# A change to a kernel

A Trainium2 kernel in raw Bass. Each change is traced through the code before it is run; then its result is given, and at the end why.

## The inputs

From the reference program:

~~~python
D_MODEL = 2048
BATCH = 1
SEQ = 512
DEPTH = 1
DEC_BATCH = 8
DEC_SEQ = 8
PAST_LEN = 4096
PAGE_SIZE = 128
CONV_DIM = D_MODEL
CONV_WIDTH = 3
GLA_HEADS = 4
GLA_DK_TOT = D_MODEL // 2
GLA_DV_TOT = D_MODEL
GLA_DK = GLA_DK_TOT // GLA_HEADS
GLA_DV = GLA_DV_TOT // GLA_HEADS
GLA_RANK = 16
GLA_TAU = 16.0
GLA_CHUNK = 64
NORM_EPS = 1e-6
SPLITS = (D_MODEL, D_MODEL, CONV_DIM, CONV_DIM, CONV_DIM, CONV_DIM,
          GLA_DK_TOT, GLA_DK_TOT, GLA_DV_TOT, GLA_DV_TOT, GLA_RANK)
IN_WIDTH = 2 * D_MODEL + 4 * CONV_DIM + 2 * GLA_DK_TOT + 2 * GLA_DV_TOT + GLA_RANK
kernel_name = "hybrid_shortconv_gla_step"
_drawn_inputs = setup_inputs
def setup_inputs(seed: int = 0) -> dict:
    key = jax.random.key(seed)
    ks = jax.random.split(key, 16)
    f32 = jnp.float32
    x_prompt = jax.random.normal(ks[0], (BATCH, SEQ, D_MODEL), f32)
    x_sample = jax.random.normal(ks[1], (DEC_BATCH, DEC_SEQ, D_MODEL), f32)
    state_conv = jax.random.normal(ks[2], (DEPTH, DEC_BATCH, CONV_WIDTH - 1, CONV_DIM), f32)
    state_gla = 0.5 * jax.random.normal(ks[3], (DEPTH, DEC_BATCH, GLA_HEADS, GLA_DK, GLA_DV), f32)
    norm_g = 1.0 + 0.02 * jax.random.normal(ks[4], (DEPTH, D_MODEL), f32)
    w_in = jax.random.normal(ks[5], (DEPTH, D_MODEL, IN_WIDTH), f32) * D_MODEL ** -0.5
    conv_w = jax.random.normal(ks[6], (DEPTH, CONV_WIDTH, CONV_DIM), f32) * CONV_WIDTH ** -0.5
    w_alpha2 = jax.random.normal(ks[7], (DEPTH, GLA_RANK, GLA_DK_TOT), f32) * GLA_RANK ** -0.5
    b_alpha = 0.01 * jax.random.normal(ks[8], (DEPTH, GLA_DK_TOT), f32)
    gla_norm_g = 1.0 + 0.02 * jax.random.normal(ks[9], (DEPTH, GLA_DV), f32)
    w_branch_a = jax.random.normal(ks[10], (DEPTH, CONV_DIM, D_MODEL), f32) * CONV_DIM ** -0.5
    w_branch_b = jax.random.normal(ks[11], (DEPTH, GLA_DV_TOT, D_MODEL), f32) * GLA_DV_TOT ** -0.5
    w_out = jax.random.normal(ks[12], (DEPTH, D_MODEL, D_MODEL), f32) * D_MODEL ** -0.5
    final_norm_g = 1.0 + 0.02 * jax.random.normal(ks[13], (D_MODEL,), f32)
    return {"x_prompt": x_prompt, "x_sample": x_sample, "state_conv": state_conv,
            "state_gla": state_gla, "norm_g": norm_g, "w_in": w_in, "conv_w": conv_w,
            "w_alpha2": w_alpha2, "b_alpha": b_alpha, "gla_norm_g": gla_norm_g,
            "w_branch_a": w_branch_a, "w_branch_b": w_branch_b, "w_out": w_out,
            "final_norm_g": final_norm_g}
def setup_inputs(seed=0):
    import zlib
    import numpy as np
    out = dict(_drawn_inputs(seed))
    spreads = {}
    factors = {'b_alpha': 8.0, 'gla_norm_g': 8.0, 'final_norm_g': 2.773}
    for name, (base, spread) in spreads.items():
        noise = np.random.default_rng([zlib.crc32(name.encode()), seed]).standard_normal(out[name].shape)
        drawn = base * np.exp(spread * noise) if base else spread * noise
        out[name] = __import__('jax').numpy.asarray(drawn.astype(out[name].dtype))
    for name, factor in factors.items():
        out[name] = (out[name] * factor).astype(out[name].dtype)
    return out
~~~

## The kernel

This version passes the check below. Parts that the changes do not touch are left out, as marked.

~~~python
from contextlib import ExitStack
import concourse.bass as bass
from concourse import mybir
ALU = mybir.AluOpType
ACT = mybir.ActivationFunctionType
AX_X = mybir.AxisListType.X
F32 = mybir.dt.float32
F32R = mybir.dt.float32r
U8 = mybir.dt.uint8
P = 128
EPS = 1e-6
TAU = 16.0
LEVELS = [64, 32, 16, 8, 4, 2, 1]
NLEVEL = len(LEVELS) + 1
STEPS = (["q"] * 2 + ["k"] * 2 + ["v"] * 4 + ["conv_c", "conv_x", "conv_b", "conv_g"] * 4
         + ["gla_gate"] * 4 + ["gate_a"] * 4 + ["gate_b"] * 4)
NSTEP = len(STEPS)
LAST_READER = {"q": "act", "k": "act", "v": "act", "conv_c": "act", "gate_a": "act", "gate_b": "act",
               "conv_x": "dve", "conv_b": "dve", "conv_g": "dve", "gla_gate": "dve"}
def hybrid_kernel(nc, x_prompt, x_sample, state_conv, state_gla, norm_g, w_in, conv_w, w_alpha2,
                  b_alpha, gla_norm_g, w_branch_a, w_branch_b, w_out, final_norm_g,
                  const_f32,
                  y_prompt, y_sample, new_conv_prompt, new_gla_prompt, new_conv_sample, new_gla_sample):
    D = x_prompt.shape[2]
    TP = x_prompt.shape[1]
    NS, LS = x_sample.shape[0], x_sample.shape[1]
    TS = NS * LS
    T = TP + TS
    H, DK, DV = state_gla.shape[2:]
    RANK = w_alpha2.shape[1]
    KT = D // P
    NT = TP // P
    KK, VV = DK // P, DV // P
    CH = KT // H
    UNIT = KT * P
    XA_STEP = 3
    SCALED_BY_DVE, SCALED_BY_ACT = (0, 1, 2), (3, 4)
    HALF = T // 2
    LAST = T - P
    S0 = P - TS
    NB = NT + NS
    assert (KT, NT, KK, VV, CH, TS, RANK) == (16, 4, 2, 4, 4, 64, 16)
# ... lines 43 to 54 left out
    za_d = nc.dram_tensor("za_d", [KT, P, 2, T], F32R, kind="Internal").ap()
    zb_d = nc.dram_tensor("zb_d", [KT, P, 2, T], F32R, kind="Internal").ap()
    gate_d = nc.dram_tensor("gate_d", [2, KT, P, T], F32, kind="Internal").ap()
    ma_d = nc.dram_tensor("ma_d", [KT, P, T], F32, kind="Internal").ap()
    ctx = ExitStack()
    with ctx:
# ... lines 61 to 63 left out
        ctx.enter_context(nc.sbuf_tensor("arena", [P, arena_bytes // 4], F32))
        size = {F32: 4, F32R: 4, U8: 1}
        cursor = {"at": base}
        def put(name, shape, dt):
            t = nc.alloc_sbuf_tensor_at(name, shape, dt, offset=cursor["at"])
            n = size[dt]
            for s in shape[1:]:
                n *= s
            cursor["at"] += (n + 31) // 32 * 32
            return t
        raw = [put(f"raw{n}", [P, UNIT], F32) for n in range(2)]
        w_hi = [put(f"w_hi{n}", [P, UNIT], F32R) for n in range(2)]
        w_lo = [put(f"w_lo{n}", [P, UNIT], F32R) for n in range(2)]
        ident = put("ident", [P, P], F32)
# ... lines 78 to 85 left out
        act_y = put("act_y", [P, KT, 2, T], F32R)
# ... lines 87 to 96 left out
        vec_rows = put("vec_rows", [P, P], F32)
# ... lines 98 to 111 left out
        s_prompt = put("s_prompt", [P, KK, DV], F32)
        z_tile = put("z_tile", [P, 2, T], F32R)
        u_tile = put("u_tile", [P, TP + 2 + NS * (LS + 2)], F32)
        ssq = put("ssq", [P, P], F32)
        rstd = put("rstd", [P, P], F32)
        decay_end = put("decay_end", [P, KK, NB], F32)
        w2h = put("w2h", [RANK, DK], F32)
        conv_tail = put("conv_tail", [P, CH, 2 * NS + 2], F32)
        cursor["at"] = max(cursor["at"], staging_end)
        lr_t = put("lr_t", [P, T], F32)
        cvec = put("cvec", [P, 64], F32)
        conv_state = put("conv_state", [P, KT, 2 * NS], F32)
        masks = put("masks", [P, NLEVEL, P], U8)
# ... lines 125 to 128 left out
        acc = [ctx.enter_context(nc.psum_tensor(f"acc{n}", [P, 1024], F32)) for n in range(2)]
        bank = ctx.enter_context(nc.psum_tensor("bank", [P, 4, 512], F32))
        A0 = 512 - HALF
        cbal, cconv, cgla = 0, 8, 8 + 3 * KT
        NVEC = cgla + VV
        G4 = 4
        NXT = (NT + 1) * (KT // G4)
        S = {}
        def sem(name):
            S[name] = ctx.enter_context(nc.semaphore(name))
            return S[name]
        const_in, ident_in, g_in = sem("const_in"), sem("ident_in"), sem("g_in")
        x_in = [sem(f"x_in{n}") for n in range(NT + 1)]
        raw_in = [sem(f"raw_in{n}") for n in range(2)]
        lr_zero = sem("lr_zero")
        hi_ready, lo_ready, unit_done = sem("hi_ready"), sem("lo_ready"), sem("unit_done")
        act_freed, dve_freed = sem("act_freed"), sem("dve_freed")
        act_self, dve_self, passed = sem("act_self"), sem("dve_self"), sem("passed")
        sq_done, eps_set, rms_in, x_scaled, vec_t, vec_ready, cst_t, cst_ready = (
            sem(n) for n in ("sq_done", "eps_set", "rms_in", "x_scaled", "vec_t", "vec_ready", "cst_t", "cst_ready"))
        xt_done, h_hi, h_lo = sem("xt_done"), sem("h_hi"), sem("h_lo")
        w2_in, logits, abs_done, neg_part, soft_part, cum_ready = (
            sem(n) for n in ("w2_in", "logits", "abs_done", "neg_part", "soft_part", "cum_ready"))
        eb_ready, qe_ready, kd_diff, kd_exp, kd_ready, kd_turned, kd_saved = (
            sem(n) for n in ("eb_ready", "qe_ready", "kd_diff", "kd_exp", "kd_ready", "kd_turned", "kd_saved"))
        lvl_diff, lvl_exp, lvl_ready, gram_done, lvl_merged = (
            sem(n) for n in ("lvl_diff", "lvl_exp", "lvl_ready", "gram_done", "lvl_merged"))
        v_turned, v_saved = sem("v_turned"), sem("v_saved")
# ... lines 157 to 176 left out
        START = 1
        block = ctx.enter_context(nc.Block())
        U_BODY = 1
        U_A = U_BODY + H * NSTEP
        U_B = U_A + KT
        U_O = U_B + KT
        U_END = U_O + KT
        act_upto = [sum(LAST_READER.get(k) == "act" for k in STEPS[:s + 1]) for s in range(NSTEP)]
        dve_upto = [sum(LAST_READER.get(k) == "dve" for k in STEPS[:s + 1]) for s in range(NSTEP)]
        ACT_PER, DVE_PER = act_upto[-1], dve_upto[-1]
        ACT0 = 1
        def wait_turn(eng, s, value):
            eng.wait_ge(s, value)
            eng.sem_inc(passed, 1)
        def load_unit(sp, u, src, par):
            if not isinstance(u, int) or u >= 2:
                wait_turn(sp, lo_ready, u - 1 + START)
            k, c = src.shape[1], src.shape[2]
            sp.dma_start(raw[par][:, :].rearrange("p (k c) -> p k c", k=k), src).then_inc(raw_in[par], 16)
        def round_hi(act, u, par, turns):
            act.wait_ge(raw_in[par], 16 * turns)
            if not isinstance(u, int) or u >= 2:
                act.wait_ge(unit_done, u - 1 + START)
            nc.scalar.activation(w_hi[par][:, :], raw[par][:, :], ACT.Copy).then_inc(hi_ready, 1)
        def subtract_lo(dve, u, par):
            dve.wait_ge(hi_ready, u + 1)
            nc.vector.tensor_tensor(w_lo[par][:, :], raw[par][:, :], w_hi[par][:, :].bitcast(F32),
                                    ALU.subtract).then_inc(lo_ready, 1)
        PASSES = ((0, 0), (0, 1), (1, 0))
        def channel_unit(pe, u, par, x, last_tile=None):
            pe.wait_ge(lo_ready, u + 1 + START)
            out = acc[par]
            for k in range(KT):
                if last_tile and k == KT - 1:
                    pe.wait_ge(*last_tile)
                for n, (a, b) in enumerate(PASSES):
                    w = (w_hi, w_lo)[a][par][:, k * P:(k + 1) * P]
                    for j in range(2):
                        mm = nc.tensor.matmul(out[:, A0 + j * HALF:A0 + (j + 1) * HALF], w,
                                              x[:, k, b, j * HALF:(j + 1) * HALF],
                                              start=(k == 0 and n == 0), stop=(k == KT - 1 and n == 2))
            mm.then_inc(unit_done, 1)
        def par_of(s):
            return (U_BODY + s) % 2
        def turns_of(i, u_lit, per):
            return (per // 2) * i + (u_lit // 2 + 1)
        @block.sync
        def _(sp):
            sp.dma_start(ident[:, :], const_f32[:, 0:P]).then_inc(ident_in, 16)
            sp.dma_start(x_rows[:, 0, :], x_prompt[0, 0:P, :]).then_inc(x_in[0], 16)
            sp.dma_start(g_rows[:, :], norm_g[0].partition_broadcast(P)).then_inc(g_in, 16)
            for t in range(1, NT):
                sp.dma_start(x_rows[:, t, :], x_prompt[0, t * P:(t + 1) * P, :]).then_inc(x_in[t], 16)
            sp.dma_start(x_rows[0:TS, NT, :], xs_rows).then_inc(x_in[NT], 16)
            sp.wait_ge(lr_zero, 1)
            sp.dma_start(raw[0][:, :].rearrange("p (k c) -> p k c", k=KT)[:, :, 0:RANK],
                         w_in_k[:, :, c_lr:c_lr + RANK]).then_inc(raw_in[0], 16)
            def step_src(i, s):
                kind = STEPS[s]
                n = s - STEPS.index(kind)
                if kind in ("q", "k"):
                    c = (c_q if kind == "q" else c_k) + n * P + i * DK
                    return w_in_k[:, :, bass.ds(c, P)]
                if kind == "v":
                    return w_in_k[:, :, bass.ds(i * DV + (c_v + n * P), P)]
                if kind.startswith("conv"):
                    n //= 4
                c0 = {"conv_c": c_cc, "conv_x": c_cx, "conv_b": c_cb, "conv_g": c_cg,
                      "gla_gate": c_gg, "gate_a": c_ga, "gate_b": c_gb}[kind]
                return w_in_k[:, :, bass.ds(i * (CH * P) + (c0 + n * P), P)]
            with sp.Fori(0, H) as i:
                for s in range(NSTEP):
                    load_unit(sp, i * NSTEP + (U_BODY + s), step_src(i, s), par_of(s))
            for u0, w in ((U_A, w_a_k), (U_B, w_b_k), (U_O, w_o_k)):
                with sp.Fori(0, KT // 2) as i:
                    for n in range(2):
                        load_unit(sp, i * 2 + (u0 + n), w[:, :, bass.ds(i * (2 * P) + n * P, P)], (u0 + n) % 2)
            for t in SCALED_BY_DVE:
                sp.wait_ge(y_dve, SCALED_BY_DVE.index(t) + 1)
                sp.dma_start(y_prompt[0, t * P:(t + 1) * P, :], resid[:, t, :]).then_inc(y_out_sp, 16)
            sp.wait_ge(y_out_sp, 16 * len(SCALED_BY_DVE))
        @block.gpsimd
        def _(pool):
            nc.gpsimd.memset(raw[0][:, :], 0.0).then_inc(lr_zero, 1)
            pool.dma_start(vec_rows[cbal:cbal + 8, :], b_alpha[0].rearrange("(k p) -> k p", p=P)).then_inc(const_in, 16)
            pool.dma_start(vec_rows[cconv:cconv + 3 * KT, :],
                           conv_w[0].rearrange("j (k p) -> (j k) p", p=P)).then_inc(const_in, 16)
# ... lines 264 to 266 left out
            pool.dma_start(reset[:, :], const_f32[:, P:P + T]).then_inc(const_in, 16)
            pool.dma_start(seq_sel[:, :], const_f32[:, P + T:P + T + NS]).then_inc(const_in, 16)
            mask_stage = mix_tile[:, :, :].rearrange("p a t -> p (a t)")[:, 0:NLEVEL * P]
            pool.dma_start(mask_stage, const_f32[:, P + T + NS:P + T + NS + NLEVEL * P]).then_inc(const_in, 16)
            pool.wait_ge(const_in, 16 * 7)
            pool.wait_ge(xt_done, NXT)
            pool.wait_ge(vec_ready, 1)
            pool.wait_ge(cst_ready, 1)
            def head(i, last):
                pool.dma_start(w2h[:, :], w_alpha2[0, :, bass.ds(i * DK, DK)]).then_inc(w2_in, 16)
                def load_state(j):
                    if j >= 2:
                        wait_turn(pool, st_out[j % 2], i * (8 * NS) + 16 * (j // 2))
                    pool.dma_start(states[:, j % 2, :, :],
                                   state_gla[0, j, bass.ds(i, 1), :, :].rearrange("h (k p) v -> p (h k) v", p=P)
                                   ).then_inc(st_in[j % 2], 16)
                def wait_z(m):
                    step = STEPS.index("conv_g") + 4 * m if m < 4 else STEPS.index("gla_gate") + m - 4
                    wait_turn(pool, dve_freed, i * DVE_PER + dve_upto[step] + START)
                load_state(0)
                load_state(1)
                for j in range(NS):
                    wait_turn(pool, seq_upd, i * NS + (j + 1))
                    pool.dma_start(new_gla_sample[0, j, bass.ds(i, 1), :, :].rearrange("h (k p) v -> p (h k) v", p=P),
                                   states[:, j % 2, :, :]).then_inc(st_out[j % 2], 16)
                    if j + 2 < NS:
                        load_state(j + 2)
                    if j in (2, 6):
                        n = j // 4
                        wait_z(n)
                        pool.dma_start(za_d[bass.ds(i * CH + n, 1)].rearrange("k p h t -> p (k h) t"),
                                       z_tile[:, :, :]).then_inc(z_out, 16)
                for n in (2, 3):
                    wait_z(n)
                    pool.dma_start(za_d[bass.ds(i * CH + n, 1)].rearrange("k p h t -> p (k h) t"),
                                   z_tile[:, :, :]).then_inc(z_out, 16)
                    if n == 2:
                        wait_turn(pool, chunk_state, i * NT + NT)
                        pool.dma_start(new_gla_prompt[0, 0, bass.ds(i, 1), :, :].rearrange("h (k p) v -> p (h k) v", p=P),
                                       s_prompt[:, :, :]).then_inc(sp_out, 16)
                for n in range(4):
                    wait_z(4 + n)
                    pool.dma_start(zb_d[bass.ds(i * CH + n, 1)].rearrange("k p h t -> p (k h) t"),
                                   z_tile[:, :, :]).then_inc(z_out, 16)
                    if n == 0:
                        wait_turn(pool, tail_saved, i + 1)
                        pool.dma_start(new_conv_prompt[0, 0, :, bass.ds(i * (CH * P), CH * P)],
                                       mix_tile[0:2, 0, 0:CH * P]).then_inc(tail_out, 16)
                        pool.dma_start(new_conv_sample[0, :, :, bass.ds(i * (CH * P), CH * P)].rearrange("s r d -> (s r) d"),
                                       mix_tile[2:2 + 2 * NS, 0, 0:CH * P]).then_inc(tail_out, 16)
                for n in range(8):
                    wait_turn(pool, act_freed, i * ACT_PER + (ACT0 + act_upto[STEPS.index("gate_a") + n]) + START)
                    pool.dma_start(gate_d[n // 4, bass.ds(i * CH + n % 4, 1)].rearrange("k p t -> p (k t)"),
                                   gate_tile[:, n % 2, :]).then_inc(gate_out[n % 2], 16)
                    if n == 0:
                        wait_turn(pool, z_out, i * 128 + 128)
                        wait_turn(pool, sp_out, i * 16 + 16)
                        wait_turn(pool, tail_out, i * 32 + 32)
                        wait_turn(pool, st_out[0], i * (8 * NS) + 8 * NS)
                        wait_turn(pool, st_out[1], i * (8 * NS) + 8 * NS)
                    if last and XA_STEP * n < KT:
                        k0, k1 = XA_STEP * n, min(XA_STEP * (n + 1), KT)
                        pool.dma_start(act_x[:, k0:k1, :, :].rearrange("p k h t -> p k (h t)"),
                                       za_d[k0:k1].rearrange("k p h t -> p k (h t)")).then_inc(xa_in, 16)
                wait_turn(pool, gate_out[0], i * 64 + 64)
                wait_turn(pool, gate_out[1], i * 64 + 64)
# ... lines 333 to 353 left out
            def next_b(i, n):
                wait_turn(pool, mix_lo, i * 2 + (n + 1))
                pool.dma_start(mix_tile[:, n, :], ma_d[bass.ds(i * 2 + (n + 2), 1)].rearrange("k p t -> p (k t)")
                               ).then_inc(ma_in[n], 16)
                pool.dma_start(gate_tile[:, n, :], gate_d[1, bass.ds(i * 2 + (n + 2), 1)].rearrange("k p t -> p (k t)")
                               ).then_inc(gate_in[n], 16)
# ... lines 360 to 363 left out
            for t in range(NT):
                pool.dma_start(resid[:, t, :], x_prompt[0, t * P:(t + 1) * P, :]).then_inc(resid_in, 16)
            pool.dma_start(resid[0:S0, NT, :], x_prompt[0, LAST:TP, :]).then_inc(resid_in, 16)
            pool.dma_start(resid[S0:P, NT, :], xs_rows).then_inc(resid_in, 16)
            pool.dma_start(gfin[:, :], final_norm_g.partition_broadcast(P)).then_inc(resid_in, 16)
# ... lines 369 to 375 left out
        def queries(tokens, l):
            if l == len(LEVELS):
                return tokens
            B = LEVELS[l]
            return tokens.rearrange("p (c n) -> p c n", n=2 * B)[:, :, B:2 * B]
        def prompt_blocks(t, n):
            return t[:, :, 0:TP].rearrange("p k (c n) -> p k c n", n=n)
        def sample_blocks(t, n):
            return t[:, :, TP:T].rearrange("p k (c n) -> p k c n", n=n)
        @block.scalar
        def _(act):
            A = nc.scalar.activation
            act.sem_inc(act_freed, START)
            def row_root(t):
                n = P if t < NT else TS
                act.wait_ge(x_in[t], 16)
                if t:
                    act.wait_ge(sq_done, t)
                A(w_lo[1][0:n, :], x_rows[0:n, t, :], ACT.Square,
                  accum_out=stat[0:n, t:t + 1]).then_inc(sq_done, 1)
                act.wait_ge(sq_done, t + 1)
                A(stat[0:n, 16 + t:17 + t], stat[0:n, t:t + 1], ACT.Sqrt, bias=eps[0:n, :], scale=1.0 / D
                  ).then_inc(rms_in, 1)
            act.wait_ge(eps_set, 1)
            row_root(0)
            row_root(1)
            round_hi(act, 0, 0, 1)
            for t in range(NT + 1):
                if t + 2 <= NT:
                    row_root(t + 2)
                n = P if t < NT else TS
                for g in range(KT // G4):
                    act.wait_ge(xt_done, t * (KT // G4) + g + 1)
                    A(act_y[:, g * G4:(g + 1) * G4, 0, t * P:t * P + n],
                      acc[g // 2][:, g % 2 * 512:g % 2 * 512 + G4 * n].rearrange("p (k t) -> p k t", k=G4),
                      ACT.Copy).then_inc(h_hi, 1)
            round_hi(act, 1, 1, 1)
            act.wait_ge(unit_done, 1 + START)
            A(lr_t[:, 0:TP], bank[:, 2, :], ACT.Copy)
            A(lr_t[:, TP:T], bank[:, 3, 0:TS], ACT.Copy).then_inc(act_freed, 1)
            with act.Fori(0, H) as i:
                for s, kind in enumerate(STEPS):
                    n = s - STEPS.index(kind)
                    u1 = i * NSTEP + (U_BODY + s + 1)
                    round_hi(act, u1, par_of(s + 1), turns_of(i, U_BODY + s + 1, NSTEP))
                    par = par_of(s)
                    out = acc[par][:, A0:A0 + T]
                    act.wait_ge(unit_done, i * NSTEP + (U_BODY + s + 1) + START)
                    if kind == "q":
                        A(qk[:, 0, n, :], out, ACT.Copy, scale=DK ** -0.5).then_inc(act_freed, 1)
                    if kind == "k":
                        A(qk[:, 1, n, :], out, ACT.Copy).then_inc(act_freed, 1)
                    if kind == "v":
                        if n < 2:
                            act.wait_ge(dve_freed, i * DVE_PER + START)
                        else:
                            act.wait_ge(v_turned, i * VV + (n - 1))
                        A(mix_tile[:, n % 2, :], out, ACT.Copy).then_inc(act_freed, 1)
                    if kind in ("conv_c", "conv_g", "gla_gate"):
                        act.wait_ge(dve_freed, i * DVE_PER + dve_upto[s - 1] + START)
                    if s == 8:
                        act.wait_ge(v_turned, i * VV + (VV - 1))
                    if kind == "conv_c":
                        A(mix_tile[:, 0, :], out, ACT.Copy).then_inc(act_freed, 1)
                    if kind == "conv_g":
                        A(mix_tile[:, 0, :], out, ACT.Sigmoid).then_inc(cg_sig, 1)
                    if kind == "gla_gate":
                        A(mix_tile[:, 1, :], out, ACT.Sigmoid).then_inc(cg_sig, 1)
                    if kind in ("conv_g", "gla_gate"):
                        m = n // 4 if kind == "conv_g" else 4 + n
                        act.wait_ge(z_f32, i * 8 + (m + 1))
                        if m:
                            act.wait_ge(z_out, i * 128 + 16 * m)
                        A(z_tile[:, 0, :], mix_tile[:, 1, :], ACT.Copy).then_inc(z_hi, 1)
                    if kind in ("gate_a", "gate_b"):
                        m = n if kind == "gate_a" else 4 + n
                        if m >= 2:
                            act.wait_ge(gate_out[m % 2], i * 64 + 16 * (m // 2))
                        else:
                            act.wait_ge(w2_in, i * 16 + 16)
                        A(gate_tile[:, m % 2, :], out, ACT.Sigmoid).then_inc(act_freed, 1)
                    if s == 1:
                        act.wait_ge(logits, i + 1)
                        for kk in range(KK):
                            ap = bank[:, 2 * kk:2 * kk + 2, :].rearrange("p b c -> p (b c)")[:, A0:A0 + T]
                            ins = A(dec[:, kk, :], ap, ACT.Abs, bias=cvec[:, bass.ds(i * KK + (cbal + kk), 1)])
# ... lines 462 to 474 left out
                    if s == 4:
                        act.wait_ge(kd_turned, i + 1)
                        A(kd_rows[:, 0:NT, :], bank[:, 0:2, :], ACT.Copy)
                        A(kd_rows[S0:P, NT, :], bank[S0:P, 2, 0:DK], ACT.Copy).then_inc(kd_saved, 1)
                    if s == 8:
                        act.wait_ge(v_saved, i * VV + VV)
                        A(v2[S0:P, 0, :], v_rows[S0:P, NT, :], ACT.Copy)
                        A(v2[0:TS, 0, :], v_rows[S0:P, NT, :], ACT.Copy).then_inc(v2_hi, 1)
                    if 8 <= s < 8 + len(LEVELS):
                        l = s - 8
                        act.wait_ge(lvl_diff, i * len(LEVELS) + (l + 1))
                        for half, sign in ((0, -1), (1, 1)):
                            B = LEVELS[l]
# ... lines 488 to 492 left out
                    if s == 16:
                        act.wait_ge(seq_mm, i * NS + NS)
                        act.wait_ge(lvl_merged, i * NLEVEL + NLEVEL)
                        A(o_t[:, :, TP:T], bank[:, 2, 0:VV * TS].rearrange("p (v t) -> p v t", v=VV),
                          ACT.Copy).then_inc(inter_saved, 1)
                    if 17 <= s < 17 + NT:
                        c = s - 17
# ... lines 500 to 503 left out
                        A(dec[:, 0, 0:512].rearrange("p (v t) -> p v t", v=VV), ap, ACT.Square)
                        A(o_t[:, :, c * P:(c + 1) * P], ap, ACT.Copy).then_inc(chunk_sq, 1)
                    if 18 <= s <= 18 + NT:
                        c = s - 18
# ... lines 508 to 512 left out
                    if s == 24:
                        act.wait_ge(tail_turned, i + 1)
                        A(mix_tile[0:2 * NS + 2, 0, 0:CH * P], bank[0:2 * NS + 2, 0, :], ACT.Copy).then_inc(tail_saved, 1)
            with act.Fori(0, KT // 2) as i:
                for n in range(2):
                    u1 = U_A + n + 1
                    round_hi(act, i * 2 + u1, u1 % 2, turns_of(i, u1, 2))
            with act.Fori(0, KT // 2) as i:
                for n in range(2):
# ... lines 522 to 524 left out
                    A(act_x[:, bass.ds(i * 2 + n, 1), 0, :].rearrange("p k t -> p (k t)"), gate_tile[:, n, :],
                      ACT.Copy).then_inc(mix_hi, 1)
            def squares(m):
                act.wait_ge(out_sum, m + 1 + START)
                if not isinstance(m, int) or m >= 1:
                    act.wait_ge(squared, m)
                for t in range(NT + 1):
                    ins = A(mix_tile[:, :, :].rearrange("p a t -> p (a t)")[:, t * P:(t + 1) * P],
                            resid[:, t, bass.ds(m * P, P)], ACT.Square,
                            accum_out=parts[:, bass.ds(m * (NT + 1) + t, 1)])
                ins.then_inc(squared, 1)
            def out_tiles(i, first, last):
                for n in range(2):
                    u1 = U_O + n + 1
                    if not (last and n == 1):
                        round_hi(act, i * 2 + u1, u1 % 2, turns_of(i, u1, 2))
                    act.wait_ge(unit_done, i * 2 + u1 + START)
                    if not first:
                        act.wait_ge(out_turned, i * 2 + (n - 1))
                    A(gate_tile[:, n, :], acc[(U_O + n) % 2][:, A0:A0 + T], ACT.Copy).then_inc(act_freed, 1)
                    if not (first and n == 0):
                        squares(i * 2 + (n - 1))
# ... lines 547 to 555 left out
            for t in SCALED_BY_ACT:
                A(resid[:, t, :], resid[:, t, :], ACT.Copy, scale=stat[:, 24 + t:25 + t]).then_inc(y_act, 1)
        @block.tensor
        def _(pe):
            pe.sem_inc(unit_done, START)
            pe.wait_ge(ident_in, 16)
            def forget_code(t):
                n = P if t < NT else TS
                for k in range(KT):
                    for m, (a, b) in enumerate(PASSES):
                        mm = nc.tensor.matmul(bank[:, 2 + t // NT, t % NT * P:t % NT * P + n],
                                              (w_hi, w_lo)[a][0][:, k * P:(k + 1) * P],
                                              act_y[:, k, b, t * P:t * P + n],
                                              start=(k == 0 and m == 0), stop=(k == KT - 1 and m == 2))
                return mm
            for t in range(NT + 1):
                n = P if t < NT else TS
                pe.wait_ge(x_scaled, t + 1)
                for g in range(KT // G4):
                    if t:
# ... lines 576 to 581 left out
                    tr.then_inc(xt_done, 1)
                if t == 1:
                    pe.wait_ge(lo_ready, 1 + START)
                if t:
                    forget_code(t - 1)
            pe.wait_ge(const_in, 16 * 7)
            nc.tensor.transpose(bank[:, 0, 0:NVEC], vec_rows[0:NVEC, :], ident[0:NVEC, 0:NVEC]).then_inc(vec_t, 1)
            for k in range(KT):
                tr = nc.tensor.transpose(bank[:, 1, k * 2 * NS:(k + 1) * 2 * NS], conv_rows[:, k * P:(k + 1) * P],
                                         ident[0:2 * NS, 0:2 * NS])
            tr.then_inc(cst_t, 1)
            pe.wait_ge(h_lo, NXT)
            forget_code(NT).then_inc(unit_done, 1)
            with pe.Fori(0, H) as i:
                for s, kind in enumerate(STEPS):
# ... lines 597 to 602 left out
                    if LAST_READER[STEPS[k2]] == "act":
                        pe.wait_ge(act_freed, i * ACT_PER + (ACT0 + act_upto[k2] - back * ACT_PER) + START)
                    else:
                        pe.wait_ge(dve_freed, i * DVE_PER + (dve_upto[k2] - back * DVE_PER) + START)
                    channel_unit(pe, u, par, act_y)
                    if s == 1:
                        pe.wait_ge(w2_in, i * 16 + 16)
                        for kk in range(KK):
                            ap = bank[:, 2 * kk:2 * kk + 2, :].rearrange("p b c -> p (b c)")
                            for j in range(2):
                                mm = nc.tensor.matmul(ap[:, A0 + j * HALF:A0 + (j + 1) * HALF],
                                                      w2h[:, kk * P:(kk + 1) * P],
                                                      lr_t[0:RANK, j * HALF:(j + 1) * HALF], start=True, stop=True)
                        mm.then_inc(logits, 1)
                    if 5 <= s <= 8:
                        m = s - 5
                        pe.wait_ge(act_freed, i * ACT_PER + (ACT0 + act_upto[s - 1]) + START)
                        if m == 0:
                            pe.wait_ge(kd_saved, i + 1)
# ... lines 622 to 637 left out
                    if 9 <= s <= 16:
# ... lines 639 to 654 left out
                        for kk in range(KK):
                            for n2 in range(2):
                                mm = nc.tensor.matmul(bank[:, kk, :], kd_seq[:, j % 2, kk * P:(kk + 1) * P],
                                                      v2[:, n2, :], start=(n2 == 0), stop=(n2 == 1))
                        mm.then_inc(seq_mm, 1)
                        if l < len(LEVELS):
                            pe.wait_ge(lvl_ready, i * len(LEVELS) + (l + 1))
# ... lines 662 to 733 left out
            def turn_out(m, n, unordered):
                pe.wait_ge(act_freed, m + (ACT0 + H * ACT_PER + 1) + START)
                if unordered:
                    pe.wait_ge(out_sum, m - 1 + START)
                for c in range(NT + 1):
                    t0 = c * P if c < NT else LAST
                    b, o = 2 * n + c // 4, c % 4 * P
                    tr = nc.tensor.transpose(bank[:, b, o:o + P], gate_tile[:, n, t0:t0 + P], ident[:, :])
                tr.then_inc(out_turned, 1)
            def out_tiles(i, first):
                for n in range(2):
                    u = i * 2 + (U_O + n)
                    if first:
                        pe.wait_ge(dve_freed, H * DVE_PER + 2 * KT - 1 + n + START)
                        channel_unit(pe, u, (U_O + n) % 2, act_x, (mix_lo, KT))
                    else:
                        pe.wait_ge(act_freed, i * 2 + (ACT0 + H * ACT_PER + n - 1) + START)
                        channel_unit(pe, u, (U_O + n) % 2, act_x)
                    if not (first and n == 0):
                        turn_out(i * 2 + (n - 1), 1 - n, not first)
# ... lines 754 to 758 left out
        def _(dve):
            V = nc.vector
            for sm in (lo_ready, dve_freed, out_sum):
                dve.sem_inc(sm, START)
            V.memset(eps[:, :], EPS).then_inc(eps_set, 1)
            count = [0]
            base = [0]
            def link(ins):
                count[0] += 1
                ins.then_inc(dve_self, 1)
                dve.wait_ge(dve_self, base[0] + count[0])
            def refined(root, ms, eps_ap, one, two):
                link(V.reciprocal(one, root))
                if eps_ap is None:
                    link(V.tensor_tensor(two, ms, one, ALU.mult))
                else:
                    link(V.scalar_tensor_tensor(out=two, in0=ms, scalar=eps_ap, in1=one, op0=ALU.add, op1=ALU.mult))
                link(V.tensor_tensor(two, two, one, ALU.mult))
                link(V.tensor_scalar(two, two, -0.5, 1.5, ALU.mult, ALU.add))
                link(V.tensor_tensor(one, one, two, ALU.mult))
            V.memset(mean_w[:, :], 1.0 / DV)
            def scale_rows(t):
                n = P if t < NT else TS
                dve.wait_ge(rms_in, t + 1)
                link(V.tensor_scalar(stat[0:n, 8 + t:9 + t], stat[0:n, t:t + 1], 1.0 / D, EPS, ALU.mult, ALU.add))
                refined(stat[0:n, 16 + t:17 + t], stat[0:n, 8 + t:9 + t], None, stat[0:n, 24 + t:25 + t],
                        stat[0:n, 32 + t:33 + t])
                if t == 0:
                    dve.wait_ge(g_in, 16)
                V.scalar_tensor_tensor(out=x_rows[0:n, t, :], in0=x_rows[0:n, t, :], scalar=stat[0:n, 24 + t:25 + t],
                                       in1=g_rows[0:n, :], op0=ALU.mult, op1=ALU.mult).then_inc(x_scaled, 1)
            scale_rows(0)
            for t in range(NT + 1):
                if t < NT:
                    scale_rows(t + 1)
                if t == 0:
                    subtract_lo(dve, 0, 0)
                n = P if t < NT else TS
                for g in range(KT // G4):
                    dve.wait_ge(h_hi, t * (KT // G4) + g + 1)
                    hk = act_y[:, g * G4:(g + 1) * G4, :, t * P:t * P + n]
                    V.tensor_tensor(hk[:, :, 1, :],
                                    acc[g // 2][:, g % 2 * 512:g % 2 * 512 + G4 * n].rearrange("p (k t) -> p k t", k=G4),
                                    hk[:, :, 0, :].bitcast(F32), ALU.subtract).then_inc(h_lo, 1)
            dve.wait_ge(const_in, 16 * 7)
            V.tensor_copy(masks[:, :, :].rearrange("p l t -> p (l t)"),
                          mix_tile[:, :, :].rearrange("p a t -> p (a t)")[:, 0:NLEVEL * P])
            dve.wait_ge(vec_t, 1)
            V.tensor_copy(cvec[:, 0:NVEC], bank[:, 0, 0:NVEC]).then_inc(vec_ready, 1)
            dve.wait_ge(cst_t, 1)
            V.tensor_copy(conv_state[:, :, :].rearrange("p k r -> p (k r)"), bank[:, 1, 0:KT * 2 * NS]
                          ).then_inc(cst_ready, 1)
            SELF0 = count[0]
            subtract_lo(dve, 1, 1)
            SELF_PER = 56
            with dve.Fori(0, H) as i:
                count[0] = 0
                base[0] = i * SELF_PER + SELF0
                def level_diff(l):
                    B = LEVELS[l]
                    ins = None
                    for view, ok in ((prompt_blocks, True), (sample_blocks, 2 * B <= LS)):
                        if ok:
                            c = view(cum, 2 * B)
                            for kk in range(KK):
                                ref = c[:, kk, :, B - 1:B].to_broadcast(list(c[:, kk].shape))
                                ins = V.tensor_tensor(view(dec, 2 * B)[:, kk], c[:, kk], ref, ALU.subtract)
                    ins.then_inc(lvl_diff, 1)
                def level_mult(l):
                    B = LEVELS[l]
                    tt = T if 2 * B <= LS else TP
                    dve.wait_ge(lvl_exp, i * len(LEVELS) + (l + 1))
                    for half, src in ((0, 1), (1, 0)):
                        for kk in range(KK):
                            a = dec[:, kk, 0:tt].rearrange("p (c n) -> p c n", n=2 * B)[:, :, half * B:(half + 1) * B]
                            b = qk[:, src, kk, 0:tt].rearrange("p (c n) -> p c n", n=2 * B)[:, :, half * B:(half + 1) * B]
                            ins = V.tensor_tensor(a, a, b, ALU.mult)
                    ins.then_inc(lvl_ready, 1)
                for s, kind in enumerate(STEPS):
# ... lines 838 to 848 left out
                    if kind == "conv_x":
# ... lines 850 to 853 left out
                        V.tensor_copy(us[:, :, 0:2], conv_state[:, bass.ds(i * CH + c, 1), :]
                                      .rearrange("p k (s r) -> p (k s) r", r=2))
                        dve.wait_ge(act_freed, i * ACT_PER + (ACT0 + act_upto[s - 1]) + START)
                        dve.wait_ge(unit_done, i * NSTEP + (U_BODY + s + 1) + START)
                        V.tensor_tensor(u_tile[:, 2:TP + 2], mix_tile[:, 0, 0:TP], out[:, 0:TP], ALU.mult)
# ... lines 859 to 1038 left out
            def add_turned(m, n):
                dve.wait_ge(out_turned, m + 1)
                two = bank[:, 2 * n:2 * n + 2, :].rearrange("p b c -> p (b c)")
                dst = resid[:, :, bass.ds(m * P, P)]
                V.tensor_tensor(dst, dst, two[:, 0:(NT + 1) * P].rearrange("p (t c) -> p t c", c=P), ALU.add
                                ).then_inc(out_sum, 1)
            def weight(m):
                dve.wait_ge(squared, m + 1)
                dst = resid[:, :, bass.ds(m * P, P)]
                g = gfin[:, bass.ds(m * P, P)].rearrange("p (o c) -> p o c", o=1).to_broadcast([P, NT + 1, P])
                V.tensor_tensor(dst, dst, g, ALU.mult).then_inc(weighted, 1)
            def out_tiles(i, first, last):
                for n in range(2):
                    u1 = U_O + n + 1
                    if not (last and n == 1):
                        subtract_lo(dve, i * 2 + u1, u1 % 2)
                    if first and n == 1:
                        dve.wait_ge(resid_in, 16 * (NT + 3))
                    if not (first and n == 0):
                        add_turned(i * 2 + (n - 1), 1 - n)
                    if not first:
                        weight(i * 2 + (n - 2))
# ... lines 1061 to 1080 left out
_INS = ["x_prompt", "x_sample", "state_conv", "state_gla", "norm_g", "w_in", "conv_w", "w_alpha2", "b_alpha",
# ... lines 1082 to 1096 left out
def kernel(**inputs):
# ... lines 1098 to 1103 left out
    for name in _INS:
        a = _np.ascontiguousarray(inputs[name])
        arrays[f"in_{name}"] = a
        args.append(nc.dram_tensor(f"in_{name}", a.shape, _mybir.dt.from_np(a.dtype), kind="ExternalInput").ap())
# ... lines 1108 to 1111 left out
    args.append(nc.dram_tensor("in_const_f32", a.shape, _mybir.dt.float32, kind="ExternalInput").ap())
# ... lines 1113 to 1115 left out
    for n, shape in enumerate(outs):
        args.append(nc.dram_tensor(f"out_{n}", shape, _mybir.dt.float32, kind="ExternalOutput").ap())
# ... lines 1118 to 1121 left out
~~~

## The check

Each version is built for the chip and then run in the instruction-level simulator with its race detector on. The run must end, and the outputs must be finite and agree with the reference within bounds. A version can fail by a data race, a semaphore race, a deadlock, NaN or inf, wrong values, a read of memory that it has not written, or a refusal by the build. The simulator fills memory that was never written with NaN and refuses most reads of bytes that still belong to an earlier tile.

## Change 1, to the kernel above

~~~diff
--- before.py
+++ after.py
@@ -33,6 +33,7 @@
     KK, VV = DK // P, DV // P
     CH = KT // H
     UNIT = KT * P
+    LR_LO = 32
     XA_STEP = 3
     SCALED_BY_DVE, SCALED_BY_ACT = (0, 1, 2), (3, 4)
     HALF = T // 2
@@ -115,7 +116,7 @@
         ssq = put("ssq", [P, P], F32)
         rstd = put("rstd", [P, P], F32)
         decay_end = put("decay_end", [P, KK, NB], F32)
-        w2h = put("w2h", [RANK, DK], F32)
+        w2h = put("w2h", [LR_LO + RANK, DK], F32)
         conv_tail = put("conv_tail", [P, CH, 2 * NS + 2], F32)
         cursor["at"] = max(cursor["at"], staging_end)
         lr_t = put("lr_t", [P, T], F32)
@@ -147,6 +148,7 @@
         sq_done, eps_set, rms_in, x_scaled, vec_t, vec_ready, cst_t, cst_ready = (
             sem(n) for n in ("sq_done", "eps_set", "rms_in", "x_scaled", "vec_t", "vec_ready", "cst_t", "cst_ready"))
         xt_done, h_hi, h_lo = sem("xt_done"), sem("h_hi"), sem("h_lo")
+        lr_sum, w2_zero = sem("lr_sum"), sem("w2_zero")
         w2_in, logits, abs_done, neg_part, soft_part, cum_ready = (
             sem(n) for n in ("w2_in", "logits", "abs_done", "neg_part", "soft_part", "cum_ready"))
         eb_ready, qe_ready, kd_diff, kd_exp, kd_ready, kd_turned, kd_saved = (
@@ -272,8 +274,11 @@
             pool.wait_ge(xt_done, NXT)
             pool.wait_ge(vec_ready, 1)
             pool.wait_ge(cst_ready, 1)
+            nc.gpsimd.memset(w2h[:, :], 0.0).then_inc(w2_zero, 1)
+            pool.wait_ge(w2_zero, 1)
             def head(i, last):
-                pool.dma_start(w2h[:, :], w_alpha2[0, :, bass.ds(i * DK, DK)]).then_inc(w2_in, 16)
+                for r0 in (0, LR_LO):
+                    pool.dma_start(w2h[r0:r0 + RANK, :], w_alpha2[0, :, bass.ds(i * DK, DK)]).then_inc(w2_in, 16)
                 def load_state(j):
                     if j >= 2:
                         wait_turn(pool, st_out[j % 2], i * (8 * NS) + 16 * (j // 2))
@@ -382,6 +387,9 @@
             return t[:, :, 0:TP].rearrange("p k (c n) -> p k c n", n=n)
         def sample_blocks(t, n):
             return t[:, :, TP:T].rearrange("p k (c n) -> p k c n", n=n)
+        def lr_parts(h):
+            prompt = bank[:, 2:4, :].rearrange("p b (q h t) -> p (b q) h t", q=2, h=2)
+            return prompt[:, :, h, :], bank[:, 0, h * TS:(h + 1) * TS]
         @block.scalar
         def _(act):
             A = nc.scalar.activation
@@ -399,10 +407,11 @@
             act.wait_ge(eps_set, 1)
             row_root(0)
             row_root(1)
-            round_hi(act, 0, 0, 1)
             for t in range(NT + 1):
                 if t + 2 <= NT:
                     row_root(t + 2)
+                if t == 1:
+                    round_hi(act, 0, 0, 1)
                 n = P if t < NT else TS
                 for g in range(KT // G4):
                     act.wait_ge(xt_done, t * (KT // G4) + g + 1)
@@ -411,8 +420,8 @@
                       ACT.Copy).then_inc(h_hi, 1)
             round_hi(act, 1, 1, 1)
             act.wait_ge(unit_done, 1 + START)
-            A(lr_t[:, 0:TP], bank[:, 2, :], ACT.Copy)
-            A(lr_t[:, TP:T], bank[:, 3, 0:TS], ACT.Copy).then_inc(act_freed, 1)
+            A(lr_t[:, 0:TP].rearrange("p (c t) -> p c t", c=NT), lr_parts(0)[0], ACT.Copy)
+            A(lr_t[:, TP:T], lr_parts(0)[1], ACT.Copy).then_inc(act_freed, 1)
             with act.Fori(0, H) as i:
                 for s, kind in enumerate(STEPS):
                     n = s - STEPS.index(kind)
@@ -452,7 +461,7 @@
                         if m >= 2:
                             act.wait_ge(gate_out[m % 2], i * 64 + 16 * (m // 2))
                         else:
-                            act.wait_ge(w2_in, i * 16 + 16)
+                            act.wait_ge(w2_in, i * 32 + 32)
                         A(gate_tile[:, m % 2, :], out, ACT.Sigmoid).then_inc(act_freed, 1)
                     if s == 1:
                         act.wait_ge(logits, i + 1)
@@ -561,12 +570,10 @@
             pe.wait_ge(ident_in, 16)
             def forget_code(t):
                 n = P if t < NT else TS
+                out = bank[:, 2 + t // 2, t % 2 * 256:t % 2 * 256 + 2 * n] if t < NT else bank[:, 0, 0:2 * n]
                 for k in range(KT):
-                    for m, (a, b) in enumerate(PASSES):
-                        mm = nc.tensor.matmul(bank[:, 2 + t // NT, t % NT * P:t % NT * P + n],
-                                              (w_hi, w_lo)[a][0][:, k * P:(k + 1) * P],
-                                              act_y[:, k, b, t * P:t * P + n],
-                                              start=(k == 0 and m == 0), stop=(k == KT - 1 and m == 2))
+                    mm = nc.tensor.matmul(out, w_hi[0][:, k * P:(k + 1) * P],
+                                          act_y[:, k, :, t * P:t * P + n], start=(k == 0), stop=(k == KT - 1))
                 return mm
             for t in range(NT + 1):
                 n = P if t < NT else TS
@@ -585,7 +592,7 @@
                 if t:
                     forget_code(t - 1)
             pe.wait_ge(const_in, 16 * 7)
-            nc.tensor.transpose(bank[:, 0, 0:NVEC], vec_rows[0:NVEC, :], ident[0:NVEC, 0:NVEC]).then_inc(vec_t, 1)
+            nc.tensor.transpose(bank[:, 1, 256:256 + NVEC], vec_rows[0:NVEC, :], ident[0:NVEC, 0:NVEC]).then_inc(vec_t, 1)
             for k in range(KT):
                 tr = nc.tensor.transpose(bank[:, 1, k * 2 * NS:(k + 1) * 2 * NS], conv_rows[:, k * P:(k + 1) * P],
                                          ident[0:2 * NS, 0:2 * NS])
@@ -606,13 +613,14 @@
                         pe.wait_ge(dve_freed, i * DVE_PER + (dve_upto[k2] - back * DVE_PER) + START)
                     channel_unit(pe, u, par, act_y)
                     if s == 1:
-                        pe.wait_ge(w2_in, i * 16 + 16)
+                        pe.wait_ge(w2_in, i * 32 + 32)
+                        pe.wait_ge(lr_sum, 1)
                         for kk in range(KK):
                             ap = bank[:, 2 * kk:2 * kk + 2, :].rearrange("p b c -> p (b c)")
                             for j in range(2):
                                 mm = nc.tensor.matmul(ap[:, A0 + j * HALF:A0 + (j + 1) * HALF],
                                                       w2h[:, kk * P:(kk + 1) * P],
-                                                      lr_t[0:RANK, j * HALF:(j + 1) * HALF], start=True, stop=True)
+                                                      lr_t[0:LR_LO + RANK, j * HALF:(j + 1) * HALF], start=True, stop=True)
                         mm.then_inc(logits, 1)
                     if 5 <= s <= 8:
                         m = s - 5
@@ -791,8 +799,6 @@
             for t in range(NT + 1):
                 if t < NT:
                     scale_rows(t + 1)
-                if t == 0:
-                    subtract_lo(dve, 0, 0)
                 n = P if t < NT else TS
                 for g in range(KT // G4):
                     dve.wait_ge(h_hi, t * (KT // G4) + g + 1)
@@ -800,16 +806,26 @@
                     V.tensor_tensor(hk[:, :, 1, :],
                                     acc[g // 2][:, g % 2 * 512:g % 2 * 512 + G4 * n].rearrange("p (k t) -> p k t", k=G4),
                                     hk[:, :, 0, :].bitcast(F32), ALU.subtract).then_inc(h_lo, 1)
+                if t == 0:
+                    dve.wait_ge(hi_ready, 1)
+                    lr_w = w_hi[0][:, :].rearrange("p (k c) -> p k c", k=KT)
+                    V.tensor_tensor(lr_w[:, :, LR_LO:LR_LO + RANK],
+                                    raw[0][:, :].rearrange("p (k c) -> p k c", k=KT)[:, :, 0:RANK],
+                                    lr_w[:, :, 0:RANK].bitcast(F32), ALU.subtract).then_inc(lo_ready, 1)
+            subtract_lo(dve, 1, 1)
             dve.wait_ge(const_in, 16 * 7)
             V.tensor_copy(masks[:, :, :].rearrange("p l t -> p (l t)"),
                           mix_tile[:, :, :].rearrange("p a t -> p (a t)")[:, 0:NLEVEL * P])
             dve.wait_ge(vec_t, 1)
-            V.tensor_copy(cvec[:, 0:NVEC], bank[:, 0, 0:NVEC]).then_inc(vec_ready, 1)
+            V.tensor_copy(cvec[:, 0:NVEC], bank[:, 1, 256:256 + NVEC]).then_inc(vec_ready, 1)
             dve.wait_ge(cst_t, 1)
             V.tensor_copy(conv_state[:, :, :].rearrange("p k r -> p (k r)"), bank[:, 1, 0:KT * 2 * NS]
                           ).then_inc(cst_ready, 1)
             SELF0 = count[0]
-            subtract_lo(dve, 1, 1)
+            dve.wait_ge(act_freed, ACT0 + START)
+            lr_p, lr_s = lr_t[:, 0:TP].rearrange("p (c t) -> p c t", c=NT), lr_t[:, TP:T]
+            V.tensor_tensor(lr_p, lr_p, lr_parts(1)[0], ALU.add)
+            V.tensor_tensor(lr_s, lr_s, lr_parts(1)[1], ALU.add).then_inc(lr_sum, 1)
             SELF_PER = 56
             with dve.Fori(0, H) as i:
                 count[0] = 0
~~~

### Trace

1. Hunks in order.
 - `LR_LO = 32` is added.
 - `w2h` goes from 16 to 48 partitions, with 1024 bytes per partition as before.
 - Semaphores `lr_sum` and `w2_zero` are added.
 - Pool zeroes `w2h`, then loads rows 0..15 and 32..47 for each head, so `w2_in` gains 32 per head.
 - `lr_parts(h)` gives views of banks 2, 3 and 0.
 - ACT moves `round_hi(act, 0, 0, 1)` to t == 1 and copies `lr_parts(0)` into `lr_t`. Its `w2_in` wait becomes `i * 32 + 32`.
 - PE `forget_code` makes one pass with 2n columns, and the sample tile goes to bank 0.
 - The `vec_rows` transpose moves from bank 0 to bank 1, columns 256..313.
 - PE's logits matmul uses 48 rows and waits on `w2_in` and `lr_sum`.
 - DVE writes the low weights into `w_hi[0]` columns 32..47, moves `subtract_lo(dve, 1, 1)` earlier, reads `cvec` from bank 1, and adds `lr_parts(1)` into `lr_t`.

2. Is the new arithmetic right? `raw[0]` is zeroed by Pool, and its columns 0..15 of each k are loaded after `lr_zero`. ACT rounds all of it into `w_hi[0]`. DVE then writes raw minus hi into columns 32..47. The stationary operand therefore gives hi products on output rows 0..15, lo products on rows 32..47 and zeros elsewhere. The moving operand `act_y[:, k, :, ...]` holds the hi part of x and then the lo part, so the two column halves are W·x_hi and W·x_lo. ACT copies half 0 and DVE adds half 1. Rows 0..15 and 32..47 of `w2h` both hold `w_alpha2`, so logits = w2·(hi + lo)·(x_hi + x_lo). Only the small lo·lo product is extra.

3. Are rows 16..31 finite? Those rows of `w2h` come from the memset, and `pool.wait_ge(w2_zero, 1)` precedes the first DMA. Rows 16..31 of `lr_t` come from zero columns of `w_hi[0]`. Zero times zero is finite.

4. Addresses of `lr_parts`: "p b (q h t)" with q=2, h=2 gives t=128. Token tile 0 is bank 2 columns 0..255, tile 1 is bank 2 columns 256..511, and tiles 2 and 3 are bank 3. `forget_code` writes the same places: t=0 starts at 0 of bank 2, t=3 at 256 of bank 3. The sample tile is bank 0 columns 0..127, split at 64. Each output lies in one bank. The second group's `start` in a bank clears bits and not data, and the first group is finished by then, so its values stay. Each DVE add has one PSUM input, which is legal.

5. Does the move of `round_hi` deadlock? DVE at t=0 runs `scale_rows(1)`, four h_lo subtractions, then waits `hi_ready` 1. ACT reaches `round_hi` after its t=0 copies and `row_root(3)`, which wait only on `xt_done` 1..4, `x_in` and its own `sq_done`. PE transposes t=0 before any `lo_ready` wait, then at t=1 needs `x_scaled` 2, already given, and `lo_ready` 2. Then `forget_code(0)` reads `w_hi[0]`, after the DVE write that carries `lo_ready`. No cycle.

6. `lo_ready` counts: START makes 1, unit 0 makes 2, unit 1 makes 3. SP loads u=1 at 1, u=2 at 2 and u=3 at 3, each after the subtraction that read the old `raw`. The first body `channel_unit` with u=1 waits for 3. The counts agree. For `w_lo[1]`, ACT's Square scratch writes precede `round_hi(1)` in ACT's FIFO, and DVE waits `hi_ready` 2.

7. What did the late `subtract_lo(dve, 1, 1)` guard? It came after DVE's reads of banks 0 and 1, so `lo_ready` 3 kept body PE writes off those banks. Now it precedes them. The first printed body write to banks 0 and 1 is the logits matmul at s == 1, and it waits `lr_sum` 1, raised after those copies and after the adds. That door is shut again. Lines 597 to 602 are left out.

8. `lr_t` ordering: ACT's second copy raises `act_freed` to 2, and DVE waits `ACT0 + START` = 2. PE reads `lr_t` after `lr_sum`. Before that, ACT needs `unit_done` 2 from `forget_code(NT)`, which waits on `h_lo` at NXT = 20. DVE passes through. All three engines proceed.

9. `w2_in`: head 0 ends at 32 and head 3 at 128. PE and ACT wait for 32, 64, 96 and 128, each the full total of both DMAs, so no partial fill can satisfy a wait. The wider memset follows `xt_done`, `vec_ready` and `cst_ready`, which cover the staging reads visible in the printed lines. The aliasing map is left out.

10. Now the moved transpose. PE issues `nc.tensor.transpose(bank[:, 1, 256:256 + NVEC], ...).then_inc(vec_t, 1)`, with NVEC = 8 + 48 + 2 = 58. Directly behind it come 16 transposes into `bank[:, 1, k * 16:(k + 1) * 16]`, columns 0..255 of the same bank 1. The last raises `cst_t`. Columns do not overlap, so data is safe. Before, the two targets were bank 0 and bank 1.

11. Is DVE's read held off those 16 writes? DVE does `dve.wait_ge(vec_t, 1)` and then `V.tensor_copy(cvec[:, 0:NVEC], bank[:, 1, 256:256 + NVEC])`. `vec_t` is raised by the first transpose alone. The wait on `cst_t` comes only after this copy. PE has no wait on `vec_ready` between the vec transpose and the conv transposes; the next PE wait is `h_lo`. Hence the PE writes k=0..15 and the DVE read touch bank 1, in shared quadrants (the conv transposes write all 128 partitions), with no order between them.

12. Does other ordering save it? DVE's `const_in`, `hi_ready` 2 and `h_hi` 20 waits say nothing about the conv transposes, which PE issues after its last `xt_done`. In likely timing DVE is late: it first does a 2048-element subtraction behind ACT's 2048-element round, then the mask copy, while PE's transposes are short. The accesses may never meet in time, but no semaphore says so. The Trainium skill's PSUM page says that a TensorE write and a VectorE read in one bank and quadrant collide even at disjoint columns, and that guarding must go by bank and quadrant. The unchanged code keeps vec and conv in two banks.

13. Remaining: bank 0 for `forget_code(NT)` meets no reader until ACT's wait on `unit_done`, and DVE reads bank 1 meanwhile. The 2-D output against the [2, n] moving operand has equal counts. K = 48 from partition 0 fits the array.

14. Weighing: arithmetic, counts and deadlock checks close. The one open place is bank 1, where the `cvec` copy is unordered against the 16 conv transposes. The forecast is a data race of the PSUM bank kind. The doubt is whether the detector judges by bank and order, or only by bytes or actual overlap in time, in which case the version would pass.

Verdict before the run: it fails with a data race (chance of passing: 42 in 100).

### Result

The version failed with a data race.

~~~text
PsumBankConflict: PSUM bank conflict (core 0): DVE READ(bank) and the earlier PE WRITE(bank) both use PSUM bank 5, partitions 0-31, and nothing orders them: the earlier instruction is PE instruction #161 and engine DVE is only synchronized with PE instructions through #145.
Prior Instruction I-2208 :  PE Matmult out=[dt.float32@bank_set+752:[[2048, 128], [1, 16]]] in=[dt.float32@ident_55_set:[[128, 16], [1, 16]], dt.float32@conv_rows_69_set+1920:[[2048, 16], [1, 128]]] start_tensor_calc=True stop_tensor_calc=True is_transpose=True tile_size=(32, 128) tile_position=(0, 0)  update:S[cst_t]++1
Current Instruction I-7313 : DVE TensorCopy wait:S[vec_t]>=1 out=[dt.float32@cvec_90_set:[[64, 128], [1, 60]]] in=[dt.float32@bank_set+768:[[2048, 128], [1, 60]]]  update:S[vec_ready]++1
~~~

## Trying a fix

Step 11 found this: DVE's `cvec` copy waits only for `vec_t`, while PE #161, the k = 15 conv transpose (752 = 512 + 240), writes bank 1, PSUM bank 5. The width is 60, since VV = 4. `cst_t` must precede the copy.

~~~diff
--- before.py
+++ after.py
@@ -818,6 +818,6 @@
                           mix_tile[:, :, :].rearrange("p a t -> p (a t)")[:, 0:NLEVEL * P])
             dve.wait_ge(vec_t, 1)
+            dve.wait_ge(cst_t, 1)
             V.tensor_copy(cvec[:, 0:NVEC], bank[:, 1, 256:256 + NVEC]).then_inc(vec_ready, 1)
-            dve.wait_ge(cst_t, 1)
             V.tensor_copy(conv_state[:, :, :].rearrange("p k r -> p (k r)"), bank[:, 1, 0:KT * 2 * NS]
                           ).then_inc(cst_ready, 1)
~~~

`cst_t` rises with the last conv transpose, so both DVE reads of bank 1 now follow every PE write there, and the next printed write, the logits matmul, waits for `lr_sum`. No count or address changes. PE reaches `cst_t` without waiting for `vec_ready`, so no cycle appears. The remaining risk is a second fault that the first one hid, in left-out body lines or in the widened `w2h`, whose staging overlap is not printed. Chance of passing: 85 in 100.

The patched version passed the check.

The pass confirms that waiting for `cst_t` orders the copy behind the transposes; the patched version was not run on a chip. It cures the fault and keeps the whole change, giving up only the freedom to copy `cvec` during the conv transposes. "`cst_t` must precede the copy" is too strong: making PE wait for `vec_ready` before the conv transposes would also order the pair. No other printed place needs the mend.

## Why change 1 failed

The deciding rule is on the Trainium skill's PSUM page: accesses by two engines are to be ordered by bank and quadrant, disjoint columns included. In the unchanged kernel the wait on `vec_t` sufficed, because `cvec` came from bank 0 while the conv transposes filled bank 1.

On a chip the page gives a collision error and wrong reads if the two meet; whether they would meet in time is not run.

The trace in hindsight. The forecast was right, and by the real cause: steps 10 and 11 found the shared bank and the wait that covers one transpose of 17.

Step 10 is false in "NVEC = 8 + 48 + 2 = 58": VV is 4, so NVEC is 56 + 4 = 60. Step 1's "columns 256..313" should read 256..315. The ranges stay disjoint from 0..255, so the finding stands. Step 10's "so data is safe" is false as well: disjoint columns do not protect a read that collides in the bank, as step 12's rule says. Step 6's "each after the subtraction that read the old `raw`" does not fit u=1, which fills `raw[1]` for the first time on the START count.

The doubt in step 14, whether the detector judges by order or by bytes, is settled: it reports disjoint columns of one bank as unordered. Step 12's timing remark remains a guess. Steps 7 and 9 leaned on left-out lines; the patched version keeps what they examined, and its pass named no second fault.

To carry over. When a change moves a PSUM result into a bank that later TensorE instructions also write, check that each of those writes that shares a 32-partition quadrant with the read is ordered before the read or after it, even where the columns are disjoint.
